# A change to a kernel

A Trainium2 kernel in raw Bass. Each change is traced through the code before it is run; then its result is given, and at the end why.

## The inputs

From the reference program:

~~~python
D_MODEL = 1024
BATCH = 1
SEQ = 512
DEPTH = 1
SSM_HEADDIM = 64
SSM_HEADS = 16
SSM_INNER = SSM_HEADS * SSM_HEADDIM
SSM_GROUPS = 2
SSM_HPG = SSM_HEADS // SSM_GROUPS
SSM_STATE = 64
CONV_K = 4
CHUNK = 128
CONV_DIM = SSM_INNER + 2 * SSM_GROUPS * SSM_STATE
ATT_HEADS = 8
ATT_HEADDIM = 128
ATT_INNER = ATT_HEADS * ATT_HEADDIM
Q_BLOCK = 128
N_BRANCHES = 2
EPS = 1e-6
IN_SPLITS = (SSM_INNER, CONV_DIM, SSM_HEADS, ATT_INNER, ATT_INNER, ATT_INNER, ATT_INNER, ATT_HEADS, N_BRANCHES * D_MODEL)
IN_COLS = int(sum(IN_SPLITS))
DEPTH_2 = 2
N_A = DEPTH_2 // 2
N_B = DEPTH_2 - N_A
N_HEADS = 16
HEAD_DIM = D_MODEL // N_HEADS
CONV_W = 31
FFN_DIM = 2816
FFN_CONV_W = 3
PLE_DIM = 256
LN_EPS = 1e-5
DN_ALPHA = (2.0 * DEPTH_2) ** 0.25
DN_BETA = (8.0 * DEPTH_2) ** -0.25
_drawn_inputs = setup_inputs
def setup_inputs(seed=0):
    out = dict(first_inputs(seed))
    for name, value in second_inputs(seed + 1).items():
        if name != "x":
            out[name + "_2"] = value
    return out
def setup_inputs(seed=0):
    import zlib
    import numpy as np
    out = dict(_drawn_inputs(seed))
    spreads = {}
    factors = {'b_ada': 8.0,
     'norm_w': 4.372,
     'conv_b': 25.32,
     'd_skip': 200.0,
     'ssm_norm_w': 6.897,
     'b_gate': 29.973,
     'a_pw1_b_2': 8.0,
     'a_dw_b_2': 6.556,
     'a_ln_g_2': 75.281,
     'a_ln_b_2': 70.806,
     'a_pw2_b_2': 24.338,
     'ffn_conv_b_2': 8.0}
    for name, (base, spread) in spreads.items():
        noise = np.random.default_rng([zlib.crc32(name.encode()), seed]).standard_normal(out[name].shape)
        drawn = base * np.exp(spread * noise) if base else spread * noise
        out[name] = __import__('jax').numpy.asarray(drawn.astype(out[name].dtype))
    for name, factor in factors.items():
        out[name] = (out[name] * factor).astype(out[name].dtype)
    return out
~~~

## The kernel

This version passes the check below. Parts that the changes do not touch are left out, as marked.

~~~python
from contextlib import ExitStack
import numpy as np
import concourse.bass as bass
from concourse import mybir
F32 = mybir.dt.float32
F32R = mybir.dt.float32r
BF16 = mybir.dt.bfloat16
ACT = mybir.ActivationFunctionType
ALU = mybir.AluOpType
AX_X = mybir.AxisListType.X
P = 128
D = 1024
T = 512
# ... lines 14 to 77 left out
class Chain:
    def __init__(self, eng, sem):
        self.eng, self.sem, self.base, self.k = eng, sem, 0, 0
    def did(self, ins):
        ins.then_inc(self.sem, 1)
        self.k += 1
    def settle(self, but=0):
        self.eng.wait_ge(self.sem, self.base + self.k - but)
# ... lines 86 to 104 left out
def build(nc, w, w_ada, w_small, w_ple, p_t, x_t, par, out):
    with ExitStack() as ctx:
# ... lines 107 to 110 left out
        def sem(name):
            return ctx.enter_context(nc.semaphore(name))
# ... lines 113 to 122 left out
        HT = T // 2
        ACC = at("ACC", 188, [P, 2, 2, HT])
        S01 = at("S01", 188, [P, T])
        SQ = at("SQ", 192, [P, 2, T])
        VAR = at("VAR", 196, [P, 2, HT])
# ... lines 128 to 194 left out
        GX = small("GX", [P, KC])
        CSIL = small("CSIL", [P, KC])
        COLS = small("COLS", [P, 7])
        MEANC, ONEC, NEGC, EPS_LN, EPS_RMS, SGN, PAIRC = (COLS[:, i:i + 1] for i in range(7))
        STAT = small("STAT", [P, 3, NT * FOX_HEADS])
        TOK = small("TOK", [P, 3, NT, SSM_HEADS])
        EL = small("EL", [P, HPG, NT])
        AEXP = small("AEXP", [P, 1])
        CSX = small("CSX", [P, T], F32R)
        SEL = small("SEL", [P, 64], F32R)
        TRIR = small("TRIR", [P, P + 1], F32R)
        assert base + o * KB <= nc.sbuf_usable_end, (o, (nc.sbuf_usable_end - base) / KB)
        SWR = at("SWR", A + 84, [P, KC, SMALL])
        SWH = at("SWH", A + 86, [P, KC, SMALL], F32R)
        SWL = at("SWL", A + 88, [P, KC, SMALL], F32R)
        PS = ctx.enter_context(nc.psum_tensor("PS", [P, 8, T], F32))
        NB, MB = PS[:, 4, :], PS[:, 5, :]
        def col(name, i=0, n=1):
            return PAR[:, PCOL[name] + i:PCOL[name] + i + n]
        def dcol(name, i):
            if isinstance(i, int):
                return col(name, i)
            return PAR[:, bass.ds(i + PCOL[name], 1)]
        def rows(t, i, n):
            return t[:, i:i + n, :] if isinstance(i, int) else t[:, bass.ds(i, n), :]
        par_in, x_in, sw_in, c_ready = sem("par_in"), sem("x_in"), sem("sw_in"), sem("c_ready")
        ada_in = [sem(f"ada_in{k}") for k in range(KC)]
        const_ready = sem("const_ready")
        act_own, dve_own, pool_own = sem("act_own"), sem("dve_own"), sem("pool_own")
        raw_in = [sem("raw_in0"), sem("raw_in1")]
        w_hi, w_lo = sem("w_hi"), sem("w_lo")
        slot_done = sem("slot_done")
        tok_done = sem("tok_done")
        bank_free = sem("bank_free")
        sw_hi, sw_lo = sem("sw_hi"), sem("sw_lo")
        ada_sum, ada_ps, ada_ready = sem("ada_sum"), sem("ada_ps"), sem("ada_ready")
        sq_ready, sq_used, std_ready = sem("sq_ready"), sem("sq_used"), sem("std_ready")
        t_ready, hi_ready, h_ready = sem("t_ready"), sem("hi_ready"), sem("h_ready")
        sum_ready, mean_ready, cen_ready = sem("sum_ready"), sem("mean_ready"), sem("cen_ready")
        xc_ready = sem("xc_ready")
        dt_ps, dt_u, dt_e, dt_w, dt_l, dt_x, dt_d, dt_rows = (sem(s) for s in (
            "dt_ps", "dt_u", "dt_e", "dt_w", "dt_l", "dt_x", "dt_d", "dt_rows"))
        tok_ps, tok_ready, bt_ps, bt_ready, cb_ps, cb_ready = (sem(s) for s in (
            "tok_ps", "tok_ready", "bt_ps", "bt_ready", "cb_ps", "cb_ready"))
        xt_ps, xt_used, e_ps, e_exp, ce_ready, st_ps, st_ready = (sem(s) for s in (
            "xt_ps", "xt_used", "e_ps", "e_exp", "ce_ready", "st_ps", "st_ready"))
        seg_ps, seg_ready, seg_exp, mt_ready, y_ps, y_used = (sem(s) for s in (
            "seg_ps", "seg_ready", "seg_exp", "mt_ready", "y_ps", "y_used"))
        zs_ready, yz_ready = sem("zs_ready"), sem("yz_ready")
        sig_ready = sem("sig_ready")
        lg_ready, nm_ready, p_exp, pn_ready, tr_ready, pt_ready, pv_done, ot_ready = (sem(s) for s in (
            "lg_ready", "nm_ready", "p_exp", "pn_ready", "tr_ready", "pt_ready", "pv_done", "ot_ready"))
        za_ready, ya_ready, ya_hi, ya_lo = (sem(s) for s in ("za_ready", "ya_ready", "ya_hi", "ya_lo"))
        mg_ready, mg_hi, mg_lo = sem("mg_ready"), sem("mg_hi"), sem("mg_lo")
        hc_hi, hc_lo, dw_hi, dw_lo, dg_ready, cp_ps = (sem(s) for s in (
            "hc_hi", "hc_lo", "dw_hi", "dw_lo", "dg_ready", "cp_ps"))
        sele_ready = sem("sele_ready")
        cs_ready, csx_hi, csx_lo = sem("cs_ready"), sem("csx_hi"), sem("csx_lo")
        ple_in, ple_hi, ple_lo, pg_ready, pg_used = (sem(s) for s in (
            "ple_in", "ple_hi", "ple_lo", "pg_ready", "pg_used"))
        gc_ready, sl_ready, ff_hi, ff_lo = (sem(s) for s in ("gc_ready", "sl_ready", "ff_hi", "ff_lo"))
        tri_ready = sem("tri_ready")
        sz_ps, sz_exp, sp_ready, sp_hi, sp_lo = (sem(s) for s in (
            "sz_ps", "sz_exp", "sp_ready", "sp_hi", "sp_lo"))
        tri_done, a_ready, sb_pv = (sem(s) for s in ("tri_done", "a_ready", "sb_pv"))
        so_hi, so_lo = sem("so_hi"), sem("so_lo")
        qk_hi = sem("qk_hi")
        s01_ready, m0_ps, d_ready, lsq_ready, lsq_used = (sem(s) for s in (
            "s01_ready", "m0_ps", "d_ready", "lsq_ready", "lsq_used"))
        half_done, st_acc, lst_ps, shift_sq, var_ready, lstd_ready = (sem(s) for s in (
            "half_done", "st_acc", "lst_ps", "shift_sq", "var_ready", "lstd_ready"))
        lt_ready, lhi_ready, ln_ready = sem("lt_ready"), sem("lhi_ready"), sem("ln_ready")
        out_ready, out_done = sem("out_ready"), sem("out_done")
        ADA_PARTS = (1, 0, 2)
        N_X, N_SSM, N_FINAL, N_CONV = range(4)
        LN_OF = {N_CONV: 0}
        LN_AFTER = {"pw2": 0, "down0": 1, "wo": 2, "down1": 3}
        NP = KC // 2
        KH = 4
        def cols(h):
            return slice(h * HT, (h + 1) * HT)
        def pair(t, p, cc=slice(0, T)):
            return t[:, 2 * p:2 * p + 2, cc]
        def per_group(stage):
            return DOWN_S if stage.startswith("down") else 1
        def last_bank(stage):
            return 2 * ((GROUP0[stage] + COUNT[stage] // per_group(stage) - (per_group(stage) == 1)) % 2)
        SIG0, _n = {}, 0
        for s in ("ssm_out", "att_out", "pw1", "gate0", "gate1"):
            SIG0[s] = _n
            _n += COUNT[s]
        K_PART = [range(0), range(0, 4), range(4, 8), range(0)]
        GATE_LAG = 3
        def ple_bank(layer, j):
            return 2 * ((GROUP0[f"gate{layer}"] + 1) % 2) if j % 2 else 6
        SB_OFF = {0: 0, 1: T, 3: T + 3 * P, 2: 2 * T}
        SB_PARTS = (slice(T, SBC), slice(0, T))
        block = ctx.enter_context(nc.Block())
        @block.gpsimd
        def _(pool):
            own = Chain(pool, pool_own)
            own.did(nc.gpsimd.memset(IDENT[:], 0.0))
            own.did(nc.gpsimd.memset(IDB[:], 0.0))
            own.did(nc.gpsimd.memset(M_FOX[:], 0.0))
            own.did(nc.gpsimd.memset(M_SB[:], 0.0))
            own.did(nc.gpsimd.memset(M_SSM[:], 0.0))
            own.did(nc.gpsimd.memset(TRI[:], -1.0))
            own.did(nc.gpsimd.memset(CS[:], 0.0))
            for c, v in ((MEANC, 1.0 / D), (ONEC, 1.0), (NEGC, -1.0), (EPS_LN, LN_EPS), (EPS_RMS, RMS_EPS),
                         (PAIRC, 1.0 / (2 * P))):
                own.did(nc.gpsimd.memset(c, v))
            own.did(nc.gpsimd.memset(SGN[0:32], 1.0))
            own.settle()
            own.did(nc.gpsimd.memset(SGN[32:64], -1.0))
            own.settle()
            def select(t, op, fill, cm, step):
                nc.gpsimd.affine_select(out=t[:], in_=t[:], compare_op=op, fill=fill, base=0,
                                        pattern=[[step, P]], channel_multiplier=cm).then_inc(const_ready, 1)
            select(IDENT, ALU.not_equal, 1.0, 1, -1)
            select(IDB, ALU.not_equal, 1.0, 1, -1)
            select(M_FOX, ALU.is_ge, NEG, 1, -1)
            select(M_SB, ALU.is_gt, NEG, -1, 1)
            select(M_SSM, ALU.is_ge, NEG, -1, 1)
            select(TRI, ALU.is_ge, 0.0, 1, -1)
            for stage in ("pw2", "down0", "wo"):
                i = LN_AFTER[stage]
                for h in range(2):
                    for p in range(NP):
                        pool.wait_ge(lhi_ready, 2 * NP * i + NP * h + p + 1)
                        nc.gpsimd.tensor_tensor(pair(L, p, cols(h)), pair(X, p, cols(h)),
                                                pair(H, p, cols(h)).bitcast(F32), ALU.subtract).then_inc(ln_ready, 1)
        @block.sync
        def _(sp):
            sp.dma_start(PAR[:], par).then_inc(par_in, 16)
            sp.dma_start(X[:], x_t).then_inc(x_in, 16)
            sp.dma_start(SWR[:], w_small).then_inc(sw_in, 16)
            sp.wait_ge(ada_in[KC - 3], 16)
            for g in range(2):
                sp.dma_start(RAW[:, g], w[g]).then_inc(raw_in[g], 16)
            n = NSLOTS - 2
# ... lines 335 to 347 left out
        def _(pe):
# ... lines 349 to 410 left out
            def norm(n):
                for m in range(KC):
                    pe.wait_ge(sq_ready, KC * n + m + 1)
                    nc.tensor.matmul(NB, MEANC.to_broadcast([P, P]), TT[:, m % 2, :], start=m == 0,
                                     stop=m == KC - 1).then_inc(sq_used, 1)
            def mean(n):
                pe.wait_ge(sum_ready, LN_OF[n] + 1)
                nc.tensor.matmul(MB, MEANC.to_broadcast([P, P]), TT[:, 2, :], start=True,
                                 stop=True).then_inc(mean_ready, 1)
            def ln_shift(stage):
                pe.wait_ge(s01_ready, LN_AFTER[stage] + 1)
                nc.tensor.matmul(PS[:, 6, :], PAIRC.to_broadcast([P, P]), S01[:], start=True,
                                 stop=True).then_inc(m0_ps, 1)
            def ln_stats(stage, h):
                pe.wait_ge(st_acc, 2 * LN_AFTER[stage] + h + 1)
                nc.tensor.matmul(PS[:, 4 + h, :], MEANC.to_broadcast([P, P]), ACC[:, h].rearrange("p a t -> p (a t)"),
# ... lines 427 to 446 left out
            def first_slot(stage, after, units, stats_midway):
# ... lines 448 to 450 left out
                for h in range(2):
                    for k in range(KC):
                        if stats_midway and h == 0 and k == 2:
                            ln_stats(after, 1)
                        if k % 2 == 0:
                            pe.wait_ge(ln_ready, 2 * NP * LN_AFTER[after] + NP * h + k // 2 + 1)
# ... lines 457 to 529 left out
            def seg(h):
# ... lines 531 to 535 left out
                nc.tensor.matmul(ps, SEL[:, h:h + 1].to_broadcast([P, P]), CSX[:], start=True, stop=False)
                nc.tensor.matmul(ps, IDB[:], M_SSM[:].unsqueeze(1).to_broadcast([P, NT, P]), start=False,
# ... lines 538 to 570 left out
            def logits(i):
# ... lines 572 to 581 left out
                nc.tensor.matmul(ps[:, 0:n], SEL[:, 32 + h:33 + h].to_broadcast([P, P]), CSX[:, 0:n], start=False,
# ... lines 583 to 690 left out
            def tri(h):
# ... lines 692 to 694 left out
                for ex, ready in ((EXH[h % 2], sp_hi), (EXL[h % 2], sp_lo)):
                    pe.wait_ge(ready, 2 * h + 1)
                    for kc in (1, 2, 3, 0):
                        if kc == 0:
                            pe.wait_ge(ready, 2 * h + 2)
                        for jc in range(kc, NT):
                            o = SB_OFF[kc] + (jc - kc) * P
                            w = T - jc * P
                            lhs = TRIR[:, 0:P] if kc == jc else TRIR[:, P:P + 1].to_broadcast([P, P])
# ... lines 704 to 727 left out
        def _(act):
            own = Chain(act, act_own)
            a = nc.scalar.activation
            tables = nc.scalar.preload_act_table_set
# ... lines 732 to 748 left out
            def squares(n, src, ready=None):
                tables("sqrt_and_others")
# ... lines 751 to 757 left out
                a(TT[:, 2, :], NB, ACT.Sqrt, bias=EPS_LN if n in LN_OF else EPS_RMS).then_inc(std_ready, 1)
            def norm_hi(n, dst, hi, bias=None, func=ACT.Identity, ms=range(KC)):
                for m in ms:
                    act.wait_ge(t_ready, KC * n + m + 1)
                    if bias is None:
                        a(hi[:, m, :], dst[:, m, :], ACT.Copy).then_inc(hi_ready, 1)
                    else:
                        a(hi[:, m, :], dst[:, m, :], func, bias=bias(m))
                        a(dst[:, m, :], dst[:, m, :], func, bias=bias(m)).then_inc(hi_ready, 1)
# ... lines 767 to 770 left out
            a(AEXP[0:SSM_HEADS], PAR[0:SSM_HEADS, PCOL["a_log"]:PCOL["a_log"] + 1], ACT.Exp).then_inc(c_ready, 1)
# ... lines 772 to 778 left out
            for m in range(KC):
                act.wait_ge(t_ready, m + 1)
                a(H[:, m, :], XN[:, m, :], ACT.Identity, bias=ADAV[:, m:m + 1], scale=GX[:, m:m + 1])
                a(XN[:, m, :], XN[:, m, :], ACT.Identity, bias=ADAV[:, m:m + 1],
                  scale=GX[:, m:m + 1]).then_inc(hi_ready, 1)
# ... lines 784 to 789 left out
            tables("silu_and_others")
            slots("xbc", xbc, head=2, tail=1)
            act.wait_ge(dt_u, 2)
            a(SM[0:SMALL, 1, :], SM[0:SMALL, 1, :], ACT.Exp).then_inc(dt_e, 1)
            act.wait_ge(dt_w, 1)
            a(SM[0:SMALL, 3, :], SM[0:SMALL, 2, :], ACT.Ln).then_inc(dt_l, 1)
# ... lines 796 to 800 left out
            a(SM[0:SSM_HEADS, 1, :], SM[0:SSM_HEADS, 1, :], ACT.Exp).then_inc(dt_d, 1)
# ... lines 802 to 804 left out
            for r in range(HPG):
                act.wait_ge(e_ps, r + 1)
                a(EL[:, r, :], PS[:, 6 + r % 2, P - 1::P], ACT.Exp)
                a(CE[:, r, :], PS[:, 6 + r % 2, :], ACT.Exp).then_inc(e_exp, 1)
            def copy(stage, dst, m0, scale):
                def body(s, p):
                    evacuated(s, stage)
                    act.wait_ge(bank_free, s.val(1, GROUP0[stage]))
                    a(rows(dst, s.val(2, m0), 2), PS[:, 2 * p:2 * p + 2, :], ACT.Copy,
                      scale=scale).then_inc(bank_free, 1)
# ... lines 815 to 820 left out
            for h in range(SSM_HEADS):
# ... lines 822 to 826 left out
                a(MT[:, h % 2, :], MT[:, h % 2, :], ACT.Exp).then_inc(seg_exp, 1)
# ... lines 828 to 831 left out
            tables("silu_and_others")
# ... lines 833 to 835 left out
            def gates(stage, bias0, name):
                def body(s, p):
                    evacuated(s, stage)
                    a(TT[:, p, :], PS[:, 2 * p + 1, :], ACT.Sigmoid,
                      bias=dcol(name, s.val(1, bias0))).then_inc(sig_ready, 1)
# ... lines 841 to 863 left out
            tables("sigmoid_and_others")
            slots("ssm_out", gates("ssm_out", 0, "b_gate"))
            slots("v", v_copy("v", VTOK_F, 0), head=COUNT["v"])
            tables("exp_and_others")
# ... lines 868 to 891 left out
            for i in range(n + 2):
# ... lines 893 to 897 left out
                if i < n:
# ... lines 899 to 902 left out
                    a(TT[:, i % 4, 0:w_], PS[:, 4 + i % 2, 0:w_], ACT.Exp, bias=STAT[:, 0, i:i + 1],
# ... lines 904 to 906 left out
                if i % NT == 1 and i // NT >= GATE_LAG and i < n:
                    gated_hi(i // NT - GATE_LAG)
            gated_hi(FOX_HEADS - GATE_LAG)
            za(COUNT["za"] - 1)
            for m in range(FOX_HEADS - GATE_LAG + 1, FOX_HEADS):
                gated_hi(m)
            tables("sigmoid_and_others")
            def att_out(s, p):
                gates("att_out", KC, "b_gate")(s, p)
                act.wait_ge(mg_ready, s.val(1, 1))
                a(rows(MH, s.val(), 1), rows(P1, s.val(), 1), ACT.Copy).then_inc(mg_hi, 1)
            slots("att_out", att_out)
            slots("w_out", lambda s, p: None)
            act.wait_ge(bank_free, GROUP0["w_out"] + COUNT["w_out"])
            squares(N_FINAL, X)
            norm_hi(N_FINAL, X, H)
            def load_ple(layer):
                act.dma_start(PWR[:], w_ple[layer]).then_inc(ple_in, 16)
                act.dma_start(PR[:], p_t[layer]).then_inc(ple_in, 16)
            def split_ple_hi(layer):
                act.wait_ge(ple_in, 32 * (layer + 1))
                a(WPH[:], PWR[:], ACT.Copy)
                a(PPH[:], PR[:], ACT.Copy).then_inc(ple_hi, 1)
            tables("sigmoid_and_others")
            a(DW[:, 0, :], col("dw_w", 0, PE_TAPS * KC), ACT.Copy).then_inc(dw_hi, 1)
            def diagonals(s):
                p = s.odd()
                if not (isinstance(s.val(), int) and s.val() < 2):
                    act.wait_ge(cp_ps, s.val(1, -1))
                for part in range(2):
                    for k in range(PE_TAPS):
                        m = s.val(1, k * KC)
                        w_ = DW[:, part, m:m + 1] if isinstance(m, int) else DW[:, part, bass.ds(m, 1)]
                        ins = a(DG[:, p, part, k, :], IDENT[:], ACT.Identity, scale=w_.bitcast(F32))
                ins.then_inc(dg_ready, 1)
            def pw1(s, p):
                if isinstance(s.val(), int) and s.val() == 0:
                    act.wait_ge(dw_lo, 1)
                diagonals(s)
                gates("pw1", KC, "pw1_b")(s, p)
                act.wait_ge(bank_free, s.val(1, GROUP0["pw1"] + 1))
                q = s.odd()
                a(HCH[:, q:q + 1, :], rows(HC, s.val(), 1), ACT.Copy).then_inc(hc_hi, 1)
            slots("pw1", pw1, head=2)
            act.wait_ge(sum_ready, LN_OF[N_CONV] + 1)
            load_ple(0)
            squares(N_CONV, CV, (cen_ready, KC * LN_OF[N_CONV]))
            tables("silu_and_others")
            norm_hi(N_CONV, CV, YH, lambda m: col("ln_b", m), ACT.Silu)
            split_ple_hi(0)
            def ln_squares(stage, p):
                i = LN_AFTER[stage]
                if p == 0:
                    act.wait_ge(d_ready, 3 * i + 1)
                else:
                    act.wait_ge(bank_free, GROUP0[stage] + p + 1)
                    act.wait_ge(lsq_used, 3 * i + p)
                a(SQ[:], pair(X, p), ACT.Square).then_inc(lsq_ready, 1)
            def ln_half_squares(stage, h):
                i = LN_AFTER[stage]
                act.wait_ge(d_ready, 3 * i + 2 + h)
                if h == 0:
                    act.wait_ge(lsq_used, 3 * i + 3)
                a(SQ[:, :, cols(h)], pair(X, NP - 1, cols(h)), ACT.Square).then_inc(lsq_ready, 1)
            def ln_std(stage, h):
                n = 2 * LN_AFTER[stage] + h + 1
# ... lines 973 to 979 stand in the diff
                    own.did(a(X[:, m, cols(h)], X[:, m, cols(h)], ACT.Identity, bias=b(m), scale=g(m)))
                own.settle()
                a(pair(H, p, cols(h)), pair(X, p, cols(h)), ACT.Copy).then_inc(lhi_ready, 1)
            def mixed(stage, ahead=lambda: None):
                g0 = SLOT0[stage]
                split_hi(Step(0), 1, g0 + 1)
                split_hi(Step(0), 1, g0 + 2)
                ln_squares(stage, 0)
                split_hi(Step(0), 1, g0 + 3)
                ahead()
# ... lines 990 to 996 stand in the diff
            def feed_forward(layer, mix):
                def ple(j):
                    act.wait_ge(pg_ready, KC // 2 * layer + j + 1)
                    b = ple_bank(layer, j)
                    a(PO[:, 2 * j:2 * j + 2, :], PS[:, b:b + 2, :], ACT.Copy).then_inc(pg_used, 1)
                mg, mb = (lambda m: col("mix_g", KC * layer + m)), (lambda m: col("mix_b", KC * layer + m))
                ln_out(mix, 0, 0, mg, mb)
                ln_half_squares(mix, 1)
                ln_out(mix, 0, 1, mg, mb)
                ple(0)
                ln_out(mix, 0, 2, mg, mb)
                ple(1)
                ln_std(mix, 1)
                ln_out(mix, 0, 3, mg, mb)
                split_hi(Step(0), 1, SLOT0[f"gate{layer}"] + 1)
                ln_out(mix, 1, 0, mg, mb)
                ple(2)
                ln_out(mix, 1, 1, mg, mb)
                ple(3)
                ln_out(mix, 1, 2, mg, mb)
                ln_out(mix, 1, 3, mg, mb)
                gate = f"gate{layer}"
                def gate_body(s, p):
                    evacuated(s, gate)
                    act.wait_ge(bank_free, s.val(1, GROUP0[gate]))
                    a(TT[:, 0:2, :], PS[:, 2 * p:2 * p + 2, :], ACT.Sigmoid).then_inc(sig_ready, 1)
                tables("sigmoid_and_others")
                slots(gate, gate_body, head=COUNT[gate], split_first=False)
                up = f"up{layer}"
                def up_body(s, p):
                    act.wait_ge(gc_ready, s.val(1, FC * layer + 1))
                    a(TT[:, p, :], TT[:, 3, :], ACT.Silu).then_inc(sl_ready, 1)
                    act.wait_ge(bank_free, s.val(1, GROUP0[up] + 1))
                    a(rows(FH, s.val(), 1), TT[:, 3:4, :], ACT.Copy).then_inc(ff_hi, 1)
                tables("silu_and_others")
                slots(up, up_body)
                down = f"down{layer}"
                g0 = SLOT0[down]
                for n in range(DOWN_S + 1):
                    split_hi(Step(0), 1, g0 + n + 1)
                ln_squares(down, 0)
                for n in range(DOWN_S + 1, 2 * DOWN_S + 1):
                    split_hi(Step(0), 1, g0 + n + 1)
                ln_squares(down, 1)
                for n in range(2 * DOWN_S + 1, 3 * DOWN_S + 1):
# ... lines 1042 to 1048 stand in the diff
            feed_forward(0, "pw2")
            og, ob = (lambda m: col("out_g", m)), (lambda m: col("out_b", m))
            ln_out("down0", 0, 0, og, ob)
            ln_half_squares("down0", 1)
            ln_out("down0", 0, 1, og, ob)
            ln_out("down0", 0, 2, og, ob)
            ln_std("down0", 1)
            ln_out("down0", 0, 3, og, ob)
            split_hi(Step(0), 1, SLOT0["q1"] + 1)
            for p in range(NP):
                ln_out("down0", 1, p, og, ob)
            def q1_hi(s, p):
                evacuated(s, "q1")
                for u in range(2):
                    for half in range(2):
                        ins = a(QHH[64 * half:64 * half + 64, 4 * s.first + u:4 * s.first + 4:2, :],
                                PS[64 * u:64 * u + 64, 2 * p:2 * p + 2, :], ACT.Copy, scale=float(SB_DIM ** -0.5))
                ins.then_inc(qk_hi, 1)
            def k1_hi(s, p):
                evacuated(s, "k1")
                for u in range(2):
                    ins = a(KS[64 * u:64 * u + 64, 4 * s.first + u:4 * s.first + 4:2, :],
                            PS[64 * u:64 * u + 64, 2 * p:2 * p + 2, :], ACT.Copy)
                ins.then_inc(qk_hi, 1)
            slots("q1", q1_hi, head=COUNT["q1"], split_first=False)
            slots("k1", k1_hi, head=COUNT["k1"])
            act.wait_ge(bank_free, GROUP0["v1"])
            slots("v1", v_copy("v1", VTOK, V_GROUPS), head=COUNT["v1"])
            tables("natural_log_exp_and_others")
            def weights(h):
                flat = PS[:, 4 * (h % 2):4 * (h % 2) + 3, :].rearrange("p b t -> p (b t)")[:, 0:SBC]
                act.wait_ge(tri_done, h + 1)
                a(EX[h % 3][:], flat, ACT.Exp).then_inc(a_ready, 1)
            def sb_out_hi(h):
                pb = (h % 2) * 64
                act.wait_ge(sb_pv, h + 1)
                a(SYH[pb:pb + 64, h // 2, :], PS[pb:pb + 64, 4 * (h % 2) + 3, :], ACT.Copy).then_inc(so_hi, 1)
            for i in range(SB_HEADS + 2):
                if i < SB_HEADS:
                    ex = EX[i % 3]
                    flat = PS[:, 4 * (i % 2):4 * (i % 2) + 3, :].rearrange("p b t -> p (b t)")[:, 0:SBC]
                    act.wait_ge(sz_ps, i + 1)
                    if i >= 3:
                        act.wait_ge(sb_pv, i - 2)
                    own.did(a(ex[:], flat, ACT.Exp))
                    own.settle()
                    for cc in SB_PARTS:
                        a(ex[:, cc], ex[:, cc], ACT.Ln, bias=1.0).then_inc(sz_exp, 1)
                if 1 <= i <= SB_HEADS:
                    weights(i - 1)
                if i >= 2:
                    sb_out_hi(i - 2)
            act.wait_ge(so_lo, SB_HEADS)
            load_ple(1)
            mixed("wo", lambda: split_ple_hi(1))
            feed_forward(1, "wo")
            def finished(h, p):
                act.wait_ge(lt_ready, 2 * NP * LN_AFTER["down1"] + NP * h + p + 1)
                for m in (2 * p, 2 * p + 1):
                    a(X[:, m, cols(h)], X[:, m, cols(h)], ACT.Identity, bias=col("out_b", KC + m),
                      scale=col("out_g", KC + m)).then_inc(out_ready, 1)
            finished(0, 0)
            ln_half_squares("down1", 1)
            finished(0, 1)
            finished(0, 2)
            ln_std("down1", 1)
# ... lines 1115 to 1118 left out
        def _(dve):
# ... lines 1120 to 1122 left out
            def split_lo(s, mul, g):
# ... lines 1124 to 1127 left out
                v.tensor_tensor(WL[:, p], RAW[:, p], WH[:, p].bitcast(F32), ALU.subtract).then_inc(w_lo, 1)
# ... lines 1129 to 1140 left out
            def norm_out(n, src, dst, g, hi=None, lo=None, ms=range(KC)):
                if 0 in ms:
                    dve.wait_ge(std_ready, n + 1)
                    own.did(v.reciprocal(acc, acc))
                    own.settle()
                def low(m):
                    dve.wait_ge(hi_ready, KC * n + m + 1)
                    v.tensor_tensor(lo[:, m, :], dst[:, m, :], hi[:, m, :].bitcast(F32),
                                    ALU.subtract).then_inc(h_ready, 1)
# ... lines 1150 to 1156 left out
            def center(n, src):
                dve.wait_ge(mean_ready, LN_OF[n] + 1)
                for m in range(KC):
                    v.tensor_tensor(src[:, m, :], src[:, m, :], MB, ALU.subtract).then_inc(cen_ready, 1)
# ... lines 1161 to 1166 left out
            v.tensor_tensor(SWL[:], SWR[:], SWH[:].bitcast(F32), ALU.subtract).then_inc(sw_lo, 1)
            for k in range(KC):
                if k == 4:
                    dve.wait_ge(std_ready, N_X + 1)
                    own.did(v.reciprocal(acc, acc))
                    own.settle()
# ... lines 1173 to 1179 left out
                own.settle()
# ... lines 1181 to 1195 left out
            own.settle()
            own.did(v.tensor_scalar(GX[:], ADAV[:, KC:2 * KC], 1.0, None, ALU.add))
            modulation(0)
            own.settle()
            v.tensor_tensor(GX[:], GX[:], col("norm_w", 0, KC), ALU.mult).then_inc(ada_ready, 1)
            for m in range(KC):
                dve.wait_ge(hi_ready, m + 1)
                v.tensor_tensor(L[:, m, :], XN[:, m, :], H[:, m, :].bitcast(F32), ALU.subtract).then_inc(h_ready, 1)
# ... lines 1204 to 1206 left out
            for g in range(SSM_GROUPS):
                ins = v.tensor_copy(SELE[:, :, g * 64:g * 64 + 64], sel[:, g, :].unsqueeze(2).to_broadcast([P, HPG, 64]))
            ins.then_inc(sele_ready, 1)
            def xbc(s, p):
                evacuated(s, "xbc")
                for tap in range(CONV_K):
# ... lines 1213 to 1227 left out
                    if tap < CONV_K - 1:
                        own.settle()
# ... lines 1230 to 1244 left out
            own.settle()
            own.did(v.reciprocal(T0, T0))
            own.did(v.tensor_tensor(T1, T1, E, ALU.mult))
            own.settle()
            own.did(v.tensor_tensor(T0, T0, E, ALU.mult))
            dve.wait_ge(dt_l, 1)
            own.settle()
            own.did(v.tensor_tensor(T0, T0, LN1, ALU.mult))
            own.settle()
            own.did(v.tensor_tensor(T0, T0, T1, ALU.add))
            own.settle()
            own.did(v.scalar_tensor_tensor(LN1, U, 0.0, T0, ALU.max, ALU.add))
            own.settle()
            S = slice(0, SSM_HEADS)
            own.did(v.tensor_scalar(T2[S], LN1[S], AEXP[S], -1.0, ALU.mult, ALU.mult))
            own.settle()
            for c in range(NT):
                cc = slice(c * P, (c + 1) * P)
                own.did(v.tensor_tensor_scan(CS[S, cc], ONEC[S].to_broadcast([SSM_HEADS, P]), T2[S, cc], 0.0, ALU.mult,
                                             ALU.add))
            Fr = slice(32, 32 + FOX_HEADS)
            v.tensor_tensor_scan(CS[Fr, :], ONEC[Fr].to_broadcast([FOX_HEADS, T]), SM[Fr, 3, :], 0.0, ALU.mult,
                                 ALU.add).then_inc(cs_ready, 1)
            own.settle()
            cs = CS[S, :].rearrange("h (c t) -> h c t", c=NT)
            v.tensor_tensor(SM[S, 1, :].rearrange("h (c t) -> h c t", c=NT),
                            cs[:, :, P - 1:P].to_broadcast([SSM_HEADS, NT, P]), cs, ALU.subtract).then_inc(dt_x, 1)
            dve.wait_ge(csx_hi, 1)
            v.tensor_tensor(CSX[64:P], CS[0:64], CSX[0:64].bitcast(F32), ALU.subtract).then_inc(csx_lo, 1)
# ... lines 1274 to 1279 left out
            for i in range(2 * NT):
# ... lines 1281 to 1285 left out
                def scaled(dst, which):
                    return v.tensor_tensor(dst[:, c, fs].rearrange("p (h d) -> p h d", d=SSM_P), ps,
                                           TOK[:, which, c, hs].unsqueeze(2).to_broadcast([P, 8, SSM_P]), ALU.mult)
# ... lines 1289 to 1296 left out
            for c in range(NT - 1):
# ... lines 1298 to 1300 left out
                else:
                    own.did(v.tensor_tensor(ST[:, c, :].rearrange("p (r d) -> p r d", d=SSM_P),
                                            ST[:, c - 1, :].rearrange("p (r d) -> p r d", d=SSM_P),
                                            EL[:, :, c:c + 1].to_broadcast([P, HPG, SSM_P]), ALU.mult))
                    own.settle()
                    v.tensor_tensor(ST[:, c, :], ST[:, c, :], PS[:, 5, :], ALU.add).then_inc(st_ready, 1)
                dve.wait_ge(st_ready, c + 1)
            def seg(h):
# ... lines 1309 to 1311 left out
                v.tensor_tensor(MT[:, h % 2, :].rearrange("p (c t) -> p c t", c=NT),
                                PS[:, 6 + h % 2, :].rearrange("p (c t) -> p c t", c=NT),
                                TOK[:, 0, :, h:h + 1].to_broadcast([P, NT, P]), ALU.subtract).then_inc(seg_ready, 1)
# ... lines 1315 to 1355 left out
            def gated_lo(m):
                dve.wait_ge(ya_hi, m + 1)
                v.tensor_tensor(YLA[:, m, :], QK[:, m, :], YH[:, m, :].bitcast(F32), ALU.subtract).then_inc(ya_lo, 1)
# ... lines 1359 to 1361 left out
            def half_lo(g, half):
# ... lines 1363 to 1365 left out
                ins = v.tensor_tensor(WL[:, g % 2, u], RAW[:, g % 2, u], WH[:, g % 2, u].bitcast(F32), ALU.subtract)
                if half:
                    ins.then_inc(w_lo, 1)
            for i in range(n + 1):
                if i % KC in (3, 4) and i < n:
                    half_lo(SLOT0["za"] + i // KC + 1, i % KC - 3)
                if i < n:
# ... lines 1373 to 1375 left out
                    own.settle()
                    v.tensor_scalar(STAT[:, 0, i:i + 1], STAT[:, 2, i:i + 1], -1.0, None, ALU.mult).then_inc(nm_ready, 1)
                if i:
# ... lines 1379 to 1382 left out
                    own.did(v.reciprocal(STAT[:, 2, j:j + 1], STAT[:, 1, j:j + 1]))
                    own.settle()
# ... lines 1385 to 1403 left out
            def att_out(s, p):
# ... lines 1405 to 1412 left out
                v.tensor_tensor(rows(ML, s.val(), 1), p1, rows(MH, s.val(), 1).bitcast(F32),
                                ALU.subtract).then_inc(mg_lo, 1)
# ... lines 1415 to 1427 left out
            v.tensor_tensor(DW[:, 1, :], col("dw_w", 0, PE_TAPS * KC), DW[:, 0, :].bitcast(F32),
                            ALU.subtract).then_inc(dw_lo, 1)
            own.did(v.memset(acc, 0.0))
            def taps_added(s, ahead, between=None):
# ... lines 1432 to 1437 left out
                own.settle()
                own.did(v.tensor_tensor(TT[:, 2:3, :], TT[:, 2:3, :], cv, ALU.add))
            def pw1(s, p):
# ... lines 1441 to 1448 left out
                for n, k in enumerate(range(PE_TAPS, DW_K)):
# ... lines 1450 to 1455 left out
                    else:
                        own.settle(1)
                        own.did(v.scalar_tensor_tensor(dst, src, w_, dst, ALU.mult, ALU.add))
                    if n == 2:
                        dve.wait_ge(hc_hi, s.val(1, 1))
                        v.tensor_tensor(HCL[:, q:q + 1, :], hc, HCH[:, q:q + 1, :].bitcast(F32),
                                        ALU.subtract).then_inc(hc_lo, 1)
                own.settle()
                both = lambda: own.did(v.tensor_tensor(cv, cv, CVB[:], ALU.add))
                if isinstance(s.val(), int) and s.val() == 0:
                    both()
                    own.settle()
                    own.did(v.memset(acc, 0.0))
                    own.settle()
# ... lines 1470 to 1473 left out
            own.settle()
            taps_added(Step(KC - 1), 0)
            own.settle()
# ... lines 1477 to 1481 left out
            def split_ple_lo(layer):
                dve.wait_ge(ple_hi, layer + 1)
                own.did(v.tensor_tensor(WPL[:], PWR[:], WPH[:].bitcast(F32), ALU.subtract))
                v.tensor_tensor(PPL[:], PR[:], PPH[:].bitcast(F32), ALU.subtract).then_inc(ple_lo, 1)
            split_ple_lo(0)
            def ln_front(stage, first=1.0, ahead=lambda: None):
                i, per, g0, b0 = LN_AFTER[stage], per_group(stage), SLOT0[stage], GROUP0[stage]
                shift = PS[:, 6, :].unsqueeze(1).to_broadcast([P, 2, T])
# ... lines 1490 to 1503 left out
                def squared(p, start=False):
# ... lines 1505 to 1510 left out
                    own.did(v.tensor_tensor(squares, squares, s0, ALU.add))
                    own.settle()
                    v.tensor_tensor(squares, squares, s1, ALU.add).then_inc(lsq_used, 1)
                own.settle()
                splits(0, per)
                dve.wait_ge(slot_done, g0 + per)
                group(0)
                v.tensor_tensor(S01[:], X[:, 0, :], X[:, 1, :], ALU.add).then_inc(s01_ready, 1)
                splits(per, per + 1)
                dve.wait_ge(m0_ps, i + 1)
                v.tensor_tensor(pair(X, 0), pair(X, 0), shift, ALU.subtract).then_inc(d_ready, 1)
                for p in range(1, NP):
                    if first != 1.0:
                        own.did(v.scalar_tensor_tensor(pair(X, p), pair(X, p), first, shift, ALU.mult, ALU.subtract))
                    else:
                        own.did(v.tensor_tensor(pair(X, p), pair(X, p), shift, ALU.subtract))
                splits(per + 1, 2 * per)
                own.settle()
                dve.wait_ge(slot_done, g0 + 2 * per)
                group(1)
                own.did(v.tensor_tensor(sums, halves(X[:, 2, :]), halves(X[:, 3, :]), ALU.add))
                splits(2 * per, 2 * per + 1)
                squared(0, start=True)
                ahead()
                squared(1)
                splits(2 * per + 1, 3 * per)
                dve.wait_ge(slot_done, g0 + 3 * per)
                group(2)
                for m in (4, 5):
                    own.settle()
                    own.did(v.tensor_tensor(sums, sums, halves(X[:, m, :]), ALU.add))
                splits(3 * per, 3 * per + 1)
                squared(2)
                if per > 1:
                    splits(3 * per + 1, 4 * per - 1)
                    dve.wait_ge(slot_done, g0 + 4 * per - 1)
                    group(3)
                    splits(4 * per - 1, 4 * per)
            def ln_half(stage, h):
                i, per = LN_AFTER[stage], per_group(stage)
                x, acc_ = pair(X, NP - 1, cols(h)), ACC[:, h, 0, :]
                if h == 0:
                    dve.wait_ge(half_done, i + 1)
                else:
                    dve.wait_ge(slot_done, SLOT0[stage] + COUNT[stage])
                own.settle()
                v.tensor_tensor(x, x, PS[:, last_bank(stage) + h, :].rearrange("p (u t) -> p u t", u=2),
                                ALU.add).then_inc(d_ready, 1)
                dve.wait_ge(d_ready, 3 * i + 2 + h)
                ins = v.tensor_tensor(acc_, acc_, X[:, 2 * NP - 2, cols(h)], ALU.add)
                if h:
                    ins.then_inc(bank_free, 1)
                    dve.wait_ge(bank_free, GROUP0[stage] + COUNT[stage] // per + (per > 1))
                else:
                    own.did(ins)
                    own.settle()
                own.did(v.tensor_tensor(acc_, acc_, X[:, 2 * NP - 1, cols(h)], ALU.add))
            def ln_half_sums(stage, h):
                i, acc_ = LN_AFTER[stage], ACC[:, h, 1, :]
                dve.wait_ge(lsq_ready, 5 * i + 4 + h)
                dve.wait_ge(lsq_used, 3 * i + 3)
                own.did(v.tensor_tensor(acc_, acc_, SQ[:, 0, cols(h)], ALU.add))
                own.settle()
                v.tensor_tensor(acc_, acc_, SQ[:, 1, cols(h)], ALU.add).then_inc(st_acc, 1)
            def ln_var(stage, h):
                dve.wait_ge(shift_sq, 2 * LN_AFTER[stage] + h + 1)
                v.tensor_tensor(VAR[:, h], PS[:, 4 + h, HT:T], VAR[:, h], ALU.subtract).then_inc(var_ready, 1)
# ... lines 1578 to 1586 stand in the diff
                v.tensor_tensor(x, x, PS[:, 4 + h, HT:T].unsqueeze(1).to_broadcast([P, 2, HT]),
                                ALU.mult).then_inc(lt_ready, 1)
            def ln_back(stage):
                ln_half(stage, 0)
# ... lines 1591 to 1597 stand in the diff
                ln_scale(0, 1)
                ln_half_sums(stage, 1)
                ln_center(0, 2)
                ln_scale(0, 2)
                ln_center(0, 3)
# ... lines 1603 to 1609 stand in the diff
                    ln_scale(1, p)
            ln_front("pw2")
            def feed_forward(layer, mix):
                ln_back(mix)
                gate = f"gate{layer}"
                def gate_body(s, p):
                    dve.wait_ge(sig_ready, s.val(1, SIG0[gate] + 1))
                    dve.wait_ge(pg_used, s.val(1, COUNT[gate] * layer + 1))
                    own.did(v.tensor_tensor(TT[:, 0:2, :], TT[:, 0:2, :], rows(PO, s.val(2), 2), ALU.mult))
                    own.settle()
                    x = rows(X, s.val(2), 2)
                    free(s, gate, v.scalar_tensor_tensor(x, x, ALPHA, TT[:, 0:2, :], ALU.mult, ALU.add))
                slots(gate, gate_body, per=1, head=COUNT[gate])
                up = f"up{layer}"
                def up_body(s, p):
                    evacuated(s, up)
                    gate_ps = PS[:, 2 * p + 1:2 * p + 2, :]
                    c = TT[:, 3:4, :]
                    if not (isinstance(s.val(), int) and s.val(1, layer) == 0):
                        dve.wait_ge(ff_lo, s.val(1, FC * layer))
                    for d in range(FCONV_K):
                        w_ = dcol("fconv_w", s.val(1, (layer * FCONV_K + FCONV_K - 1 - d) * FC))
                        if d == 0:
                            own.did(v.tensor_scalar(c, gate_ps, w_, dcol("fconv_b", s.val(1, layer * FC)), ALU.mult,
                                                    ALU.add))
                            own.settle()
                        else:
                            ins = v.scalar_tensor_tensor(c[:, :, d:T], gate_ps[:, :, 0:T - d], w_, c[:, :, d:T],
                                                         ALU.mult, ALU.add)
                            if d == FCONV_K - 1:
                                ins.then_inc(gc_ready, 1)
                            else:
                                own.did(ins)
                                own.settle()
                    dve.wait_ge(sl_ready, s.val(1, FC * layer + 1))
                    free(s, up, v.tensor_tensor(c, TT[:, p:p + 1, :], PS[:, 2 * p:2 * p + 1, :], ALU.mult))
                    dve.wait_ge(ff_hi, s.val(1, FC * layer + 1))
                    v.tensor_tensor(rows(FL, s.val(), 1), c, rows(FH, s.val(), 1).bitcast(F32),
                                    ALU.subtract).then_inc(ff_lo, 1)
                slots(up, up_body, per=FCONV_K - 1, head=1)
                ln_front(f"down{layer}")
            feed_forward(0, "pw2")
            ln_back("down0")
            def q1_lo(s, p):
                dve.wait_ge(qk_hi, s.first + 1)
                for u in range(2):
                    r = slice(64 * u, 64 * u + 64)
                    ins = v.scalar_tensor_tensor(QL[r, 2 * s.first:2 * s.first + 2, :], PS[r, 2 * p:2 * p + 2, :],
                                                 float(SB_DIM ** -0.5),
                                                 QHH[r, 4 * s.first + u:4 * s.first + 4:2, :].bitcast(F32),
                                                 ALU.mult, ALU.subtract)
                free(s, "q1", ins)
            def k1_lo(s, p):
                dve.wait_ge(qk_hi, COUNT["q1"] + s.first + 1)
                for u in range(2):
                    r, other = slice(64 * u, 64 * u + 64), slice(64 - 64 * u, 128 - 64 * u)
                    hs = slice(4 * s.first + u, 4 * s.first + 4, 2)
                    ins = v.tensor_tensor(KS[other, hs, :], PS[r, 2 * p:2 * p + 2, :], KS[r, hs, :].bitcast(F32),
                                          ALU.subtract)
                free(s, "k1", ins)
            slots("q1", q1_lo, head=COUNT["q1"])
            slots("k1", k1_lo, head=COUNT["k1"])
            slots("v1", lambda s, p: None)
            for i in range(SB_HEADS + 2):
                if i < SB_HEADS:
                    flat = PS[:, 4 * (i % 2):4 * (i % 2) + 3, :].rearrange("p b t -> p (b t)")[:, 0:SBC]
# ... lines 1676 to 1684 left out
                    for n, cc in enumerate(SB_PARTS):
                        dve.wait_ge(sp_hi, 2 * i + n + 1)
                        v.tensor_tensor(EXL[i % 2][:, cc], ex[:, cc], EXH[i % 2][:, cc].bitcast(F32),
                                        ALU.subtract).then_inc(sp_lo, 1)
                if i >= 2:
# ... lines 1690 to 1692 left out
                    v.tensor_tensor(SYL[pb:pb + 64, h // 2, :], PS[pb:pb + 64, 4 * (h % 2) + 3, :],
                                    SYH[pb:pb + 64, h // 2, :].bitcast(F32), ALU.subtract).then_inc(so_lo, 1)
# ... lines 1695 to 1706 left out
    both = lambda a, b: [(_unit(a, j), _unit(b, j)) for j in range(a.shape[1] // P)]
# ... lines 1708 to 1765 left out
~~~

## The check

Each version is built for the chip and then run in the instruction-level simulator with its race detector on. The run must end, and the outputs must be finite and agree with the reference within bounds. A version can fail by a data race, a semaphore race, a deadlock, NaN or inf, wrong values, a read of memory that it has not written, or a refusal by the build. The simulator fills memory that was never written with NaN and refuses most reads of bytes that still belong to an earlier tile.

## Change 1, to the kernel above

~~~diff
--- before.py
+++ after.py
@@ -973,7 +973,9 @@
                 act.wait_ge(lst_ps, n)
                 a(VAR[:, h], PS[:, 4 + h, 0:HT], ACT.Square).then_inc(shift_sq, 1)
                 act.wait_ge(var_ready, n)
-                a(VAR[:, h], VAR[:, h], ACT.Sqrt, bias=EPS_LN).then_inc(lstd_ready, 1)
+                own.did(a(VAR[:, h], VAR[:, h], ACT.Ln, bias=EPS_LN))
+                own.settle()
+                a(PS[:, 4 + h, HT:T], VAR[:, h], ACT.Exp, scale=-0.5).then_inc(lstd_ready, 1)
             def ln_out(stage, h, p, g, b):
                 act.wait_ge(lt_ready, 2 * NP * LN_AFTER[stage] + NP * h + p + 1)
                 for m in (2 * p, 2 * p + 1):
@@ -990,7 +992,7 @@
                 ln_squares(stage, 1)
                 ln_squares(stage, 2)
                 split_hi(Step(0), 1, g0 + 4)
-                tables("sqrt_and_others")
+                tables("natural_log_exp_and_others")
                 ln_half_squares(stage, 0)
                 ln_std(stage, 0)
             mixed("pw2")
@@ -1042,7 +1044,7 @@
                     split_hi(Step(0), 1, g0 + n + 1)
                 ln_squares(down, 2)
                 split_hi(Step(0), 1, g0 + 3 * DOWN_S + 2)
-                tables("sqrt_and_others")
+                tables("natural_log_exp_and_others")
                 split_hi(Step(0), 1, g0 + 4 * DOWN_S)
                 ln_half_squares(down, 0)
                 ln_std(down, 0)
@@ -1578,9 +1580,8 @@
             def ln_center(h, p):
                 x = pair(X, p, cols(h))
                 own.did(v.tensor_tensor(x, x, PS[:, 4 + h, 0:HT].unsqueeze(1).to_broadcast([P, 2, HT]), ALU.subtract))
-            def ln_recip(stage, h):
+            def ln_rstd(stage, h):
                 dve.wait_ge(lstd_ready, 2 * LN_AFTER[stage] + h + 1)
-                own.did(v.reciprocal(PS[:, 4 + h, HT:T], VAR[:, h]))
             def ln_scale(h, p):
                 x = pair(X, p, cols(h))
                 own.settle()
@@ -1591,7 +1592,7 @@
                 ln_half_sums(stage, 0)
                 ln_var(stage, 0)
                 ln_center(0, 0)
-                ln_recip(stage, 0)
+                ln_rstd(stage, 0)
                 ln_scale(0, 0)
                 ln_half(stage, 1)
                 ln_center(0, 1)
@@ -1603,7 +1604,7 @@
                 ln_scale(0, 3)
                 ln_var(stage, 1)
                 ln_center(1, 0)
-                ln_recip(stage, 1)
+                ln_rstd(stage, 1)
                 ln_scale(1, 0)
                 for p in range(1, NP):
                     ln_center(1, p)
~~~

### Trace

1. Hunks in order.
 - `ln_std`: the in-place Sqrt of `VAR[:, h]` becomes a Ln in place counted on `act_own`, a settle, then an Exp with scale -0.5 into `PS[:, 4 + h, HT:T]`, which increments `lstd_ready`.
 - `mixed`: the table set becomes `natural_log_exp_and_others`.
 - `feed_forward`, down part: the same table change.
 - `ln_recip` becomes `ln_rstd`: it keeps the wait on `lstd_ready` and loses the Vector reciprocal that wrote `PS[:, 4 + h, HT:T]` and its `own.did`.
 - `ln_back`: the two calls are renamed for h = 0 and h = 1.

2. Arithmetic. Before: Vector reciprocal of sqrt(var + eps). After: exp(-0.5·ln(var + eps)). These are equal for var + eps > 0. The Trainium skill's "ScalarE: Activation LUTs" gives up to 165 ULP for exp on [1,2), about 2e-5 relative. The bound of the check is not shown, but nothing points to a gross error. The bias `EPS_LN` is a [P,1] column already used with Sqrt.

3. Shapes and legality. `VAR` is [P, 2, HT], so `VAR[:, h]` is [P, 256]. `PS[:, 4 + h, HT:T]` is [P, 256] fp32, bytes 1024 to 2047 of bank 4 or 5. ScalarE may write 4-byte elements to PSUM. No space is added.

4. Does the Exp read a finished Ln? `own.did` adds one to k and `own.settle()` waits for the full count on `act_own`. ScalarE already uses the same pair in `ln_out`. The Ln's write is therefore complete before the Exp reads it.

5. Tables. `ln_std(stage, 0)` follows the new `tables` call in `mixed` and in the down part. `ln_std(mix, 1)` in `feed_forward` comes before `tables("sigmoid_and_others")`; `ln_std("down0", 1)` and `ln_std("down1", 1)` come before any other switch. Exp and Ln share this set. Identity and Copy are in every set. Square is needed in `ln_half_squares`; the full list of the set is not shown, so no fault rests on it.

6. Bytes of `VAR`. For h = 0 at stage pw2 (index 0, n = 1): Square reads bank 4 [0:256], writes `VAR[:, 0]` and raises `shift_sq` to 1. Vector's `ln_var` waits for 1, reads `PS[:, 4, HT:T]` and `VAR[:, 0]`, writes `VAR[:, 0]` and raises `var_ready` to 1. ScalarE waits for 1, then does Ln and Exp. Vector no longer reads `VAR` after that. Each handover has a wait.

7. Bytes of `PS[:, 4, HT:T]`. The last reader of the mean square is `ln_var`, whose completion is `var_ready`; the Exp comes later. `ln_scale(0, 0)` reads the result after `ln_rstd` has waited for `lstd_ready` >= 1. For h = 1, n = 2, the same holds in bank 5. At down1 (index 3) n is 7 and 8, and the wait values match. At byte level the new write is ordered against its earlier reader and later readers.

8. Is anything else in bank 4 or 5 in use between `var_ready` and `lstd_ready`? Vector's order in `ln_back` is:
 - `ln_var(stage, 0)`, increments `var_ready`;
 - `ln_center(0, 0)`, reads `PS[:, 4 + h, 0:HT]`, bank 4, broadcast over two chunks;
 - `ln_rstd(stage, 0)`, the only wait on `lstd_ready`.
 The centre therefore comes before the wait. ScalarE's Exp waits only for `var_ready` and its own Ln, and nothing tells it that `ln_center(0, 0)` has finished. A ScalarE write of bank 4 columns 256 to 511 and a Vector read of bank 4 columns 0 to 255, on all 128 partitions, are unordered.

9. Can they meet in time? The centre covers 2 × 256 = 512 elements from PSUM: by the "VectorE: DVE Perf Modes" figures about (120 + 512)/0.96 = 658 ns from `ln_var`'s end. The Ln over 256 elements takes about (224 + 256)/1.2 = 400 ns, then the Exp begins. The Exp thus starts near 400 ns plus semaphore delay, while the centre may still be reading. Overlap is plausible, not merely formal.

10. Do disjoint columns save it? The Trainium skill's "PSUM — Partial Sum Buffer" says two different engines on the same bank and 32-partition quadrant collide even at disjoint columns, that a colliding read may return wrong data and a colliding ScalarE write is mostly dropped. The guard must be by bank. Here it is not.

11. Did the old code have this overlap? Before, between `var_ready` and `lstd_ready` ScalarE touched only `VAR`, in SBUF, and the write into bank 4 was Vector's own reciprocal, in Vector's queue behind the centre. ScalarE's other access to the bank, the Square, is closed by `ln_var`'s wait on `shift_sq`. The bank therefore had one engine at a time; the change removes that property.

12. h = 1: `ln_var(stage, 1)`, `ln_center(1, 0)` on bank 5, then `ln_rstd(stage, 1)`. The same gap repeats. The h = 0 centre for p = 3 can read bank 4 while the h = 1 Square works in bank 5; these are different banks.

13. Deadlock and counting. `lstd_ready` still gets one increment per (stage, h). The removed Vector `own.did` lowers k together with the increments, so `ln_scale`'s settle still matches and waits for the centre. ScalarE's Ln and Exp wait for nothing of Vector's beyond `var_ready`, issued before `ln_rstd`. No cycle. `TensorE`'s next write to bank 4 or 5 is partly in left-out lines; the last `lt_ready` still follows the scale that reads the result.

14. Weighing. Values, waits and counts hold at byte level. The first fault is at pw2, h = 0: ScalarE's Exp write against Vector's `ln_center(0, 0)` read in PSUM bank 4, with no wait between them. The forecast is a race by bank conflict. The remaining doubt is whether the detector works by bank or only by bytes, in which case this version would pass.

Verdict before the run: it fails with a data race (chance of passing: 36 in 100).

### Result

The version failed with a data race.

~~~text
PsumBankConflict: PSUM bank conflict (core 0): Activation WRITE(PS) and the earlier DVE READ(PS) both use PSUM bank 4, partitions 0-31, and nothing orders them: the earlier instruction is DVE instruction #710 and engine Activation is only synchronized with DVE instructions through #709.
Prior Instruction I-11176 : DVE TensorTensor out=[dt.float32@X_49_set:[[4096, 128], [512, 2], [1, 256]]] in=[dt.float32@X_49_set:[[4096, 128], [512, 2], [1, 256]], dt.float32@PS_set+2048:[[4096, 128], [0, 2], [1, 256]]] op=AluOpType.subtract  update:S[dve_own]++1
Current Instruction I-8363 : ACT Activation wait:S[act_own]>=1 out=[dt.float32@PS_set+2304:[[4096, 128], [1, 256]]] in=[dt.float32@VAR_60_set:[[512, 128], [1, 256]], 0, -0.5, 0] func=ActivationFunctionType.Exp  update:S[lstd_ready]++1
~~~

## Trying a fix

Step 8 found this: the Activation WRITE is the Exp of `ln_std`; the DVE READ, #710, is `ln_center(0, 0)` in bank 4, one past #709, `ln_var`. `var_ready` must cover the centre; issuing it inside `ln_var` mends both halves.

~~~diff
--- before.py
+++ after.py
@@ -1577,4 +1577,5 @@
             def ln_var(stage, h):
                 dve.wait_ge(shift_sq, 2 * LN_AFTER[stage] + h + 1)
+                ln_center(h, 0)
                 v.tensor_tensor(VAR[:, h], PS[:, 4 + h, HT:T], VAR[:, h], ALU.subtract).then_inc(var_ready, 1)
             def ln_center(h, p):
@@ -1592,5 +1593,4 @@
                 ln_half_sums(stage, 0)
                 ln_var(stage, 0)
-                ln_center(0, 0)
                 ln_rstd(stage, 0)
                 ln_scale(0, 0)
@@ -1604,5 +1604,4 @@
                 ln_scale(0, 3)
                 ln_var(stage, 1)
-                ln_center(1, 0)
                 ln_rstd(stage, 1)
                 ln_scale(1, 0)
~~~

The centre now stands after the wait on `shift_sq` and before the instruction that raises `var_ready`, so the Exp's wait covers both Vector reads of its bank. The counts and `ln_scale`'s settle are unchanged, no space is added, and the Square never waits for the centre, so no cycle arises. What remains is a fault at a later stage, in left-out lines that use banks 4 and 5, or the values of Ln and Exp. Chance of passing: 90 in 100.

The patched version passed the check.

The run confirms that the Exp's conflict with the centre is gone and that later stages pass in the simulator; the patched version was not run on a chip. The patch cures the fault: `var_ready` is now raised behind the centre, for h = 0 and h = 1 alike. It gives up the possible overlap of the p = 0 centre with the Ln, where the Exp alone had to wait. The h = 1 half was not tested alone.

## Why change 1 failed

The deciding rule is the PSUM page's, and the detector applies it: order accesses of two engines by bank and quadrant, not by bytes. Before the change, `v.reciprocal(PS[:, 4 + h, HT:T], VAR[:, h])` wrote these columns from Vector's own queue, so `lstd_ready` protected the data, and between `var_ready` and `lstd_ready` no second engine touched the bank.

A chip would be harmed whenever the accesses overlap: the PSUM page reports `PSUM_COLLISION`, status 1004 and wrong data in the read.

The trace in hindsight. The forecast was right. Step 8 decided it, by setting `ln_center(0, 0)` before the wait on `lstd_ready`. Step 10 is false for this pair in "a colliding ScalarE write is mostly dropped": the PSUM page says a write colliding only with a read landed intact, so the centre's read is what suffers. Step 9's "about (224 + 256)/1.2 = 400 ns" is low for a bias given as a [P, 1] pointer: the ScalarE page's measured form gives (256 + 335)/1.2, about 493 ns, still under the centre's 658 ns. The result settles step 14's doubt, since the detector works by bank. Step 12's second gap, h = 1 on bank 5, was not reached by the failing run; the patched version closes it through the same line in `ln_var`. Step 5 left the set's contents open, and step 13 left TensorE's next write to unprinted lines; the patched version passed with both as they were.

To carry over. When a result that one engine wrote into a PSUM bank is moved to another engine, list every access that another engine, the old writer above all, still issues to the same 32-partition quadrants of that bank, disjoint columns included, before its next wait on the new writer. Check that the new writer's waits cover each.
